# A change to a kernel

A Trainium2 kernel in Tile. Each change is traced through the code before it is run; then its result is given, and at the end why.

## The inputs

From the reference program:

~~~python
D_MODEL = 1024
BATCH = 1
SEQ = 512
DEPTH = 1
GRID_W = 64
CTX_LEN = 256
ATTN_HEADS = 8
ATTN_KV_HEADS = 2
ATTN_GROUP = ATTN_HEADS // ATTN_KV_HEADS
ATTN_HEAD_DIM = 64
WINDOW = 128
ATTN_BLOCK = 128
ROPE_BASE = 10000.0
DN_HEADS = 4
DN_HEAD_DIM = 128
DN_CONV = 5
DN_CHUNK = 64
ATTN_Q_W = ATTN_HEADS * ATTN_HEAD_DIM
ATTN_KV_W = ATTN_KV_HEADS * ATTN_HEAD_DIM
DN_W = DN_HEADS * DN_HEAD_DIM
MIX_W = ATTN_Q_W + DN_W
D_IN = ATTN_Q_W + 2 * ATTN_KV_W + 4 * DN_W + 4 * DN_HEADS
IN_SPLITS = (ATTN_Q_W, ATTN_Q_W + ATTN_KV_W, ATTN_Q_W + 2 * ATTN_KV_W,
             ATTN_Q_W + 2 * ATTN_KV_W + 3 * DN_W, ATTN_Q_W + 2 * ATTN_KV_W + 4 * DN_W)
PEER_HEADS = 8
PEER_N_KEYS = 128
PEER_EXPERTS = PEER_N_KEYS ** 2
PEER_KEY_HALF = 128
PEER_TOPK = 16
PEER_BLOCK = 128
DEEPNORM_ALPHA = (2 * DEPTH) ** 0.25
DEEPNORM_BETA = (8 * DEPTH) ** -0.25
LN_EPS = 1e-6
NEG_INF = -1e30
kernel_name = "hybrid_swa_gdn_peer_dit_layer"
_drawn_inputs = setup_inputs
def setup_inputs(seed: int = 0) -> dict:
    key = jax.random.key(seed)
    ks = jax.random.split(key, 22)
    d = D_MODEL
    def nrm(k, shape, s):
        return jax.random.normal(k, shape, jnp.float32) * s
    dt = jnp.exp(jax.random.uniform(ks[9], (DEPTH, 2, DN_HEADS), jnp.float32,
                                    minval=math.log(1e-3), maxval=math.log(1e-1)))
    return {
        "x": nrm(ks[0], (BATCH, SEQ, d), 1.0),
        "c": nrm(ks[1], (BATCH, d), 1.0),
        "ctx": nrm(ks[2], (BATCH, CTX_LEN, d), 1.0),
        "c_ctx": nrm(ks[3], (d,), 1.0),
        "w_ada": nrm(ks[4], (DEPTH, d, 6 * d), d ** -0.5),
        "b_ada": nrm(ks[5], (DEPTH, 6 * d), 0.02),
        "w_in": nrm(ks[6], (DEPTH, d, D_IN), d ** -0.5),
        "conv_w": nrm(ks[7], (DEPTH, DN_CONV, 3 * DN_W), DN_CONV ** -0.5),
        "a_log": jnp.log(jax.random.uniform(ks[8], (DEPTH, 2, DN_HEADS), jnp.float32,
                                            minval=1.0, maxval=16.0)),
        "dt_bias": dt + jnp.log(-jnp.expm1(-dt)),
        "sink": nrm(ks[10], (DEPTH, ATTN_HEADS), 0.5),
        "dn_norm_w": 1.0 + nrm(ks[11], (DEPTH, DN_HEAD_DIM), 0.02),
        "w_out": nrm(ks[12], (DEPTH, MIX_W, d), MIX_W ** -0.5 * DEEPNORM_BETA),
        "ln1_g": 1.0 + nrm(ks[13], (DEPTH, d), 0.02),
        "ln1_b": nrm(ks[14], (DEPTH, d), 0.02),
        "peer_wq": nrm(ks[15], (DEPTH, d, PEER_HEADS * 2 * PEER_KEY_HALF), d ** -0.5),
        "peer_sub_keys": nrm(ks[16], (DEPTH, 2, PEER_N_KEYS, PEER_KEY_HALF), PEER_KEY_HALF ** -0.5),
        "peer_u": nrm(ks[17], (DEPTH, PEER_EXPERTS, d), d ** -0.5),
        "peer_v": nrm(ks[18], (DEPTH, PEER_EXPERTS, d), DEEPNORM_BETA),
        "ln2_g": 1.0 + nrm(ks[19], (DEPTH, d), 0.02),
        "ln2_b": nrm(ks[20], (DEPTH, d), 0.02),
    }
def setup_inputs(seed=0):
    import zlib
    import numpy as np
    out = dict(_drawn_inputs(seed))
    spreads = {}
    factors = {'sink': 8.0, 'dn_norm_w': 4.209, 'ln2_g': 2.84, 'ln2_b': 2.949}
    for name, (base, spread) in spreads.items():
        noise = np.random.default_rng([zlib.crc32(name.encode()), seed]).standard_normal(out[name].shape)
        drawn = base * np.exp(spread * noise) if base else spread * noise
        out[name] = jnp.asarray(drawn.astype(out[name].dtype))
    for name, factor in factors.items():
        out[name] = (out[name] * factor).astype(out[name].dtype)
    return out
~~~

## The kernel

This version passes the check below. Parts that the changes do not touch are left out, as marked.

~~~python
import numpy as np
import concourse.bass as bass
import concourse.tile as tile
from concourse import mybir
import concourse._compat as _compat
def _warn_once_fixed(msg, *args, **kwargs):
    kwargs.pop("level", None)
_compat.warn_once_per_call_stack = _warn_once_fixed
_compat.log.warn_once_per_call_stack = _warn_once_fixed
F32 = mybir.dt.float32
F16 = mybir.dt.float16
BF16 = mybir.dt.bfloat16
I32 = mybir.dt.int32
U32 = mybir.dt.uint32
AF = mybir.ActivationFunctionType
OP = mybir.AluOpType
AX = mybir.AxisListType
D = 1024
T = 512
TC = 256
TA = T + TC
KT = D // 128
ALPHA = 2.0 ** 0.25
EPS = 1e-6
NEG = -1e30
WS = 64.0
PASS = ((0, 0), (0, 1), (1, 0))
C_IDENT, C_TRI, C_NGC, C_NGS, C_RPERM, C_ONES, C_BAND = 0, 1, 3, 5, 7, 8, 9
NC128 = 11
KB = 256
class Ev:
    def __init__(self):
        self.t = None
class Res:
    def __init__(self, items=()):
        self.q = [(0.0, n, i) for n, i in enumerate(items)]
        self.n = len(self.q)
    def give(self, t, item):
        self.n += 1
        self.q.append((t, self.n, item))
        self.q.sort(key=lambda e: e[:2])
class _Task:
    __slots__ = ("gen", "prio", "ready", "join", "pend")
    def __init__(self, gen, prio, ready):
        self.gen, self.prio, self.ready, self.join, self.pend = gen, prio, ready, 0.0, None
class Driver:
    LAT = 0.13
    def __init__(self):
        self.free = dict.fromkeys(("PE", "DVE", "ACT", "POOL", "DMA"), 0.0)
        self.ready, self.blocked = [], []
    def add(self, gen, prio=0.0, at=0.0):
        t = _Task(gen, prio, at)
        self._advance(t, None)
    def _try(self, t):
        p = t.pend
        if isinstance(p, Ev):
            if p.t is None:
                return False, None
            t.ready = max(t.ready, p.t)
# ... lines 60 to 67 left out
    def _advance(self, t, val):
        while True:
            try:
                s = t.gen.send(val)
# ... lines 72 to 74 left out
            if isinstance(s, Ev) or s[0] == "get":
                t.pend = s
                ok, val = self._try(t)
                if not ok:
                    self.blocked.append(t)
                    return
# ... lines 81 to 85 left out
            elif s[0] == "join":
                t.ready = max(t.ready, t.join)
            elif s[0] == "spawn":
                self.add(s[1], s[2], max(t.ready, t.join))
            else:
# ... lines 91 to 93 left out
    def run(self):
        while self.ready or self.blocked:
            moved = True
            while moved:
                moved = False
                for t in sorted(self.blocked, key=lambda t: t.prio):
                    ok, val = self._try(t)
                    if ok:
# ... lines 102 to 104 left out
                        break
            if not self.ready:
                if self.blocked:
                    raise RuntimeError("emission is stuck: " + str([t.gen.__name__ for t in self.blocked][:20]))
                return
            starts = [max(t.ready, self.free[t.pend[0]]) for t in self.ready]
# ... lines 111 to 123 left out
def get(res, n=1):
    return ("get", res, n)
def put(res, *items):
    return ("put", res) + items
def p16(n, m=1):
    return ("PE", m * max(0.027, n / 2400.0 + 0.0025))
def p32(n, m=1):
    return ("PE", m * max(0.214, n * 0.858 / 512))
def ptr32(m):
    return ("PE", 0.109 * m)
def dv(n, p=0, x=1):
    return ("DVE", 0.068 + n * 1.042e-3 / x + 0.062 * p)
def ac(n, p=0, sb=0):
    return ("ACT", 0.051 + 0.042 * sb + n * 0.833e-3 + 0.093 * p)
def pl(n):
    return ("POOL", 0.1 + 2.2e-3 * n)
def dm(nbytes):
    return ("DMA", nbytes / 360e3)
def later(step):
    return step + ("a",)
def layer(tc, io, dbg=None):
    nc = tc.nc
    V, A, G, PE = nc.vector, nc.scalar, nc.gpsimd, nc.tensor
    dbg = dbg or {}
    drv = Driver()
    sync = nc.sync
    def mm(out, l, r, start, stop):
        PE.matmul(out, lhsT=l, rhs=r, start=start, stop=stop, skip_group_check=True)
    apool = tc.tile_pool(name="arena", bufs=1)
    ppool = tc.tile_pool(name="psum", bufs=1, space=bass.MemoryType.PSUM)
    dpool = tc.tile_pool(name="scratch", bufs=1, space=bass.MemoryType.DRAM)
    with apool as ap_, ppool as pp_, dpool as dp_, tc.manual_schedule():
        _body(tc, nc, V, A, G, PE, io, dbg, drv, sync, mm, ap_, pp_, dp_)
def _body(tc, nc, V, A, G, PE, io, dbg, drv, sync, mm, ap_, pp_, dp_):
    ARENA = int(207.5 * KB)
    arena = ap_.tile([128, ARENA], F32, name="arena")
    banks = [pp_.tile([128, 512], F32, name=f"bank{i}") for i in range(8)]
    modrow = dp_.tile([4, D], F32, name="modrow")
    def reg(kb, shape, dt=F32):
        n = int(np.prod(shape))
        o = int(round(kb * KB))
        words = n if dt != F16 and dt != BF16 else (n + 1) // 2
        assert o + words <= ARENA, (kb, shape)
        a = arena[:, o:o + words]
        if dt != F32:
            a = a.bitcast(dt)
        if len(shape) == 1:
            return a
        names = "abcd"[:len(shape)]
        return a.rearrange(f"p ({' '.join(names)}) -> p {' '.join(names)}",
                           **{c: s for c, s in zip(names[1:], shape[1:])})
    class Bump:
        def __init__(self, kb, end):
            self.o, self.end = kb, end
        def __call__(self, shape, dt=F32):
            r = reg(self.o, shape, dt)
            w = int(np.prod(shape)) * (2 if dt in (F16, BF16) else 4)
            self.o += ((w + 31) // 32 * 32) / 1024.0
            assert self.o <= self.end + 1e-9, (self.o, self.end)
            return r
    def bk(b, shape, dt=F32):
        a = b if dt == F32 else b.bitcast(dt)
        n = int(np.prod(shape))
        a = a[:, 0:n]
        if len(shape) == 1:
            return a
        names = "abc"[:len(shape)]
        return a.rearrange(f"p ({' '.join(names)}) -> p {' '.join(names)}",
                           **{c: s for c, s in zip(names[1:], shape[1:])})
    def bc(ap, *shape):
        return ap.to_broadcast([128] + list(shape))
    def b4(ap):
        return ap[:, None, :].to_broadcast([128, 4, 128])
    def dump(name, ap):
        if name in dbg:
            sync.dma_start(dbg[name], ap)
    C = Bump(0, 17)
# ... lines 201 to 225 left out
    B = Bump(17, 69)
# ... lines 227 to 231 left out
    B = Bump(69, 101)
# ... lines 233 to 238 left out
    B = Bump(69, 101)
# ... lines 240 to 264 left out
    def unit(*kbs):
        return [reg(kb, [4, 128]) for kb in kbs]
    def solve_slot(kb, ky, kz):
        return dict(a16=reg(kb, [4, 128], F16), p=reg(kb + 1, [4, 128], F16), y=reg(ky, [4, 128], F16),
                    z=reg(kz, [4, 128], F16), z32=reg(kb, [4, 128]))
# ... lines 270 to 311 left out
    def t_const0():
        yield dm(8000)
        sync.dma_start(cc, io["cc"])
        yield ac(16)
        A.activation(sT, cc, AF.Silu)
        yield ("set", ev_c0)
    def t_pads():
        for _, _, r in list(raws.q):
            for o in (0, 514, 772):
                yield pl(2)
                G.memset(r[:, o:o + 2], 0.0)
    def t_const1():
        yield dm(128 * NC128 * 512)
        sync.dma_start(cst, io["cst"])
        yield dm(8192)
        sync.dma_start(bA[0:2], io["b_ada"][None, 0:2048].to_broadcast([2, 2048]))
        yield ("set", ev_c1)
# ... lines 329 to 365 left out
    def t_rstd():
        for t in range(6):
            yield ev_xs[t]
        yield from rsqrt(var6, rst6, tmp6)
        yield dv(6)
        V.scalar_tensor_tensor(nmr6, mean6, -1.0, rst6, op0=OP.mult, op1=OP.mult)
        yield ("set", ev_rstd)
    def ada_load(ct, hf, slot):
        yield dm(128 * 8192)
        sync.dma_start(slot, io["w_ada"][ct, :, hf * 4:hf * 4 + 4])
    def t_ada1():
        yield ev_c0
        evs = {}
        def load(ct, hf):
            s = yield get(ada_first)
            yield from ada_load(ct, hf, s)
            evs[ct, hf][1] = s
            yield ("set", evs[ct, hf][0])
# ... lines 384 to 386 left out
        for ct in range(4):
            for hf in range(2):
                yield ("spawn", load(ct, hf), 1 + 0.01 * (ct * 2 + hf))
        for ct in range(4):
            b = yield get(obk)
# ... lines 392 to 419 left out
    def t_ada2():
        yield ev_hT
        evs = {}
        def load(ct, hf):
            s = yield get(ada)
            yield from ada_load(4 + ct, hf, s)
            evs[ct, hf][1] = s
            yield ("set", evs[ct, hf][0])
        for ct in range(8):
            for hf in range(2):
                evs[ct, hf] = [Ev(), None]
                yield ("spawn", load(ct, hf), AD2 + 0.01 * (ct * 2 + hf))
        for ct in range(8):
            yield dm(2048)
# ... lines 434 to 500 left out
    NW = 21
    evD, evW, Wt, Wst = [Ev() for _ in range(NW)], [Ev() for _ in range(NW)], {}, {}
    ev_w0 = Ev()
    def t_w0():
        yield ev_mod
        yield dm(128 * KT * 144 * 4)
        sync.dma_start(w0, io["w_in0"])
        yield ac(KT * 144, 0, 1)
        A.activation(w0h[0], w0, AF.Copy, scale=WS)
        yield dv(KT * 144)
        V.scalar_tensor_tensor(w0h[1], w0, WS, w0h[0], op0=OP.mult, op1=OP.subtract)
        yield ("set", ev_w0)
    def t_wdma():
        for ti in range(NW):
            s = yield get(wst)
            yield dm(128 * 4096)
            sync.dma_start(s, io["w_int"][ti])
            Wst[ti] = s
            yield ("set", evD[ti])
    def t_wsplit():
        for ti in range(NW):
            yield evD[ti]
            hl = yield get(whl)
            s = Wst[ti]
            yield ac(1024, 0, 1)
            A.activation(hl[0], s, AF.Copy, scale=WS)
            yield dv(1024)
            V.scalar_tensor_tensor(hl[1], s, WS, hl[0], op0=OP.mult, op1=OP.subtract)
            yield put(wst, s)
            Wt[ti] = hl
            yield ("set", evW[ti])
# ... lines 532 to 561 left out
    def t_gates():
        yield ev_c2
        yield ac(8, 0, 1)
        A.activation(ea, gpar[:, 0], AF.Exp)
        yield ev_gb
        yield dv(48)
        V.tensor_scalar(u[:, :, 0:8], gb[:, :, 0:8], -1.0, None, op0=OP.mult)
        yield dv(48)
        V.tensor_tensor(u[:, :, 8:16], gb[:, :, 8:16], bc(gpar[:, 1:2], 6, 8), op=OP.add)
        yield dv(96)
        V.scalar_tensor_tensor(u2, u, -1.0, u, op0=OP.mult, op1=OP.min)
        yield ac(96, 0, 1)
        A.activation(u2, u2, AF.Exp)
        yield ac(96, 0, 1)
        A.activation(u2, u2, AF.Ln, bias=1.0)
        yield dv(96)
        V.scalar_tensor_tensor(u2, u, 0.0, u2, op0=OP.max, op1=OP.add)
        for d in range(2):
            yield later(dv(24))
            V.tensor_scalar(lb[:, d], u2[:, :, d * 4:d * 4 + 4], -1.0, None, op0=OP.mult)
            yield later(dv(24))
            V.scalar_tensor_tensor(gg[:, d], u2[:, :, 8 + d * 4:12 + d * 4], -1.0,
                                   bc(ea[:, None, d * 4:d * 4 + 4], 6, 4), op0=OP.mult, op1=OP.mult)
        yield ("join",)
        b = yield get(tr)
        gps = bk(b, [4, 24])
        yield p32(24, 4)
        for d in range(2):
            mm(gps[:, d], tri[d], gg[:, d], True, True)
            mm(gps[:, 2 + d], cst[:, C_ONES], gg[:, d], True, True)
        fl = "p d c h -> p d (c h)"
        yield dv(48)
        V.tensor_scalar(ngam.rearrange(fl, d=2), gps[:, 0:2], -1.0, None, op0=OP.mult)
        yield later(ac(48))
        A.activation(egt.rearrange(fl, d=2), gps[:, 2:4], AF.Exp)
        yield dv(48)
        V.tensor_tensor(kds.rearrange(fl, d=2), gps[:, 2:4], ngam.rearrange(fl, d=2), op=OP.add)
        yield ("join",)
        yield put(tr, b)
        yield later(dv(48))
        V.tensor_tensor(nbg, ngam, lb, op=OP.add)
        yield ac(48, 0, 1)
        A.activation(kds, kds, AF.Exp)
        yield ac(48, 0, 1)
        A.activation(beta, lb, AF.Exp)
        yield ("join",)
        yield ("set", ev_gate)
    def proj_mm(ti, b, o, n):
        wh = Wt[ti]
        ps = b[:, :n]
        for k0 in (0, 3, 6):
            ks = range(k0, min(k0 + 3, KT))
            if ti < 3:
                for k in ks:
                    yield ev_hk[k][1 if o else 0]
            yield p16(n, 3 * len(ks))
            for k in ks:
                for m, (i, j) in enumerate(PASS):
                    mm(ps, wh[j][:, k], hhl[i][:, k, o:o + n], k == 0 and m == 0, k == KT - 1 and m == 2)
# ... lines 621 to 626 left out
    def t_qkv(kind, h, ti):
# ... lines 628 to 634 left out
        yield from proj_mm(ti, pl_, 0, T)
        if not lat_only:
            yield later(ac(T))
            A.activation(raw[:, 2:514], pl_, AF.Copy, scale=1.0 / WS)
# ... lines 639 to 717 left out
    def t_cs():
        yield ev_mod
        yield dm(128 * 4096)
        sync.dma_start(cs, io["cossin"])
        yield ("set", ev_cs)
    ev_kz = Ev()
    ev_qa = [Ev() for _ in range(4)]
    def rope(raw, b2):
        yield ("PE", 0.858)
        mm(b2, cst[:, C_RPERM], raw, True, True)
        t2 = yield get(raws)
        yield dv(T)
        V.tensor_tensor(t2[:, 0:T], b2, cs[:, 1], op=OP.mult)
        yield pl(T)
        G.tensor_tensor(raw, raw, cs[:, 0], op=OP.mult)
        yield dv(T)
        V.tensor_tensor(raw, raw, t2[:, 0:T], op=OP.add)
        yield put(raws, t2)
    def t_ka():
# ... lines 737 to 751 left out
        yield put(pj, pl_, pc_)
        b2 = yield get(tr)
        yield from rope(acc[:, 0:T], b2)
        yield put(tr, b2)
        for s in range(2):
            z = slice((1 - s) * 64, (2 - s) * 64)
# ... lines 758 to 768 left out
    def t_qa(t):
# ... lines 770 to 781 left out
        yield put(pj, b)
        b2 = yield get(tr)
        yield from rope(acc[:, 0:T], b2)
        yield put(tr, b2)
        yield ac(T, 0, 1)
        A.activation(qhl[0][:, t], acc[:, 0:T], AF.Copy)
# ... lines 788 to 794 left out
    def t_z(t):
        ti = 17 + t
        yield evW[ti]
        yield ev_proj[ti - 1]
        b = yield get(pj)
        yield from proj_mm(ti, b, 0, T)
        yield put(whl, Wt[ti])
        yield ("set", ev_proj[ti])
        yield ac(T)
        A.activation(zs[:, t], b, AF.Silu, scale=1.0 / WS)
        yield put(pj, b)
        yield ("set", ev_z[t])
# ... lines 807 to 824 left out
    def t_prep(s, d):
# ... lines 826 to 835 left out
        at, keb, kd, pt, qe = un
        b, b2 = yield get(gp4, 2)
        g1, kk = bk(b, [4, 128]), bk(b2, [4, 128])
        def mask(i, last):
            mm(g1, identb, bandb[:, None, i].to_broadcast([128, 4, 128]), False, last)
# ... lines 841 to 862 left out
        V.tensor_tensor(at, at, kk, op=OP.mult)
        yield put(gp4, b2)
        yield pl(512)
        G.tensor_tensor(at, at, b4(ident), op=OP.add)
        if lat:
            for h in range(4):
                yield ev_q[h]
            yield later(pl(512))
            G.tensor_tensor(qe, keb, qhT[:, :, cols], op=OP.mult)
        yield later(ac(512, 0, 1))
        A.activation(sv["a16"], at, AF.Copy)
        y, z = sv["y"], sv["z"]
        yield dv(512)
        V.tensor_tensor(y, at, b4(m16[:, (1 - d) * 7]), op=OP.mult)
        yield ("join",)
        yield later(pl(512))
        G.tensor_tensor(keb, keb, khT[:, :, cols], op=OP.mult)
        yield later(pl(512))
        G.tensor_tensor(kd, k_tm[:, c], bc(kds[:, d, c, :, None], 4, 128), op=OP.mult)
        b = yield get(gp4)
        zp = bk(b, [4, 128], F16)
        yield p16(128, 4)
        for h in range(4):
            PE.transpose(zp[:, h], y[:, h], ident16)
        yield ac(512)
        A.activation(z, zp, AF.Copy)
        yield put(gp4, b)
        if lat:
            b = yield get(gp4)
            kq = bk(b, [4, 128])
            yield p32(128, 4)
            for h in range(4):
                mm(kq[:, h], khT[:, h, cols], qhT[:, h, cols], True, True)
            yield later(dv(512))
            V.tensor_tensor(pt, pt, kq, op=OP.mult)
            yield put(gp4, b)
        p = sv["p"]
        for l in range(1, 7):
            b, b2 = (yield get(gp4, 2)) if l < 6 else ((yield get(gp4)), None)
            tp = bk(b, [4, 128])
            yield p16(128, 4)
            for h in range(4):
                mm(tp[:, h], sv["a16"][:, h], z[:, h], True, True)
            yield dv(512)
            V.tensor_tensor(p, tp, b4(m16[:, d * 7 + l]), op=OP.mult)
            yield p16(128, 4)
            for h in range(4):
                mm(tp[:, h], y[:, h], p[:, h], True, True)
            if l < 6:
                yp = bk(b2, [4, 128])
                yield later(ac(512))
                A.activation(z, tp, AF.Copy)
                yield p16(128, 4)
                for h in range(4):
                    mm(yp[:, h], p[:, h], y[:, h], True, True)
                yield ac(512)
                A.activation(y, yp, AF.Copy)
                yield ("join",)
                yield put(gp4, b, b2)
            else:
                yield ac(512)
                A.activation(z, tp, AF.Copy)
                yp = bk(b, [4, 128], F16)
                yield p16(128, 4)
                for h in range(4):
                    PE.transpose(yp[:, h], z[:, h], ident16)
                yield later(ac(512))
                A.activation(y, yp, AF.Copy)
                yield dv(512, 0, 2)
                V.tensor_copy(sv["z32"], z)
                yield ("join",)
                yield put(gp4, b)
        b = yield get(gp4)
        ep = bk(b, [4, 128])
        yield p32(128, 4)
        for h in range(4):
            mm(ep[:, h], at[:, h], sv["z32"][:, h], True, True)
        yield dv(512)
        V.scalar_tensor_tensor(z, ep, -1024.0, b4(c1024), op0=OP.mult, op1=OP.add)
        yield p16(128, 4)
        for h in range(4):
            mm(ep[:, h], z[:, h], y[:, h], True, True)
        yield dv(512)
        V.scalar_tensor_tensor(at, ep, 1.0 / 1024.0, y, op0=OP.mult, op1=OP.add)
# ... lines 947 to 955 left out
    def t_chain(d):
# ... lines 957 to 959 left out
        S = None
        for s in range(6):
# ... lines 962 to 967 left out
            ps = bk(b, [4, 128])
            if S is None:
                r = v_tm[:, c]
            else:
# ... lines 972 to 988 left out
            if s < 5:
                if S is not None:
                    yield later(pl(512))
                    G.tensor_tensor(Sn, S, bc(egt[:, d, c, :, None], 4, 128), op=OP.mult)
# ... lines 993 to 997 left out
                yield ("join",)
                if S is None:
                    yield dv(512)
                    V.tensor_copy(Sn, ps)
# ... lines 1002 to 1025 left out
            S = Sn
        yield ("set", ev_chain[d])
    gsl = Res([gtb])
    def put_mix(k0, c, src):
        hi, lo = mix[c]
        yield ac(512)
        A.activation(hi[:, k0:k0 + 4], src, AF.Copy)
        yield dv(512)
        V.tensor_tensor(lo[:, k0:k0 + 4], src, hi[:, k0:k0 + 4], op=OP.subtract)
# ... lines 1035 to 1063 left out
    def t_attn(i):
# ... lines 1065 to 1073 left out
        ob = bk(obb, [8, 64])
        sc = yield get(sm4)
        nm = sc[:, 0:8]
        den = sc[:, 8:24].rearrange("p (a h) -> p a h", a=2)
        es = sc[:, 24:32]
        dd = sc[:, 32:40]
        mx = sc[:, 40:56].rearrange("p (a h) -> p a h", a=2)
        if nk == 2:
            yield pl(8)
# ... lines 1083 to 1086 left out
        def stream(s):
            for t in range(4):
# ... lines 1089 to 1118 left out
                P = yield get(Pslots)
# ... lines 1120 to 1129 left out
                PT = yield get(PTslots)
# ... lines 1131 to 1156 left out
            if left[0] == 0:
                yield ("set", done)
        yield ("spawn", stream(0), 11 + 0.1 * i)
        yield ("spawn", stream(1), 11 + 0.1 * i)
        yield done
        yield dv(8)
# ... lines 1163 to 1173 left out
        yield put(obk, obb)
        yield put(sm4, sc)
        b = yield get(at3)
        ps = bk(b, [4, 128])
# ... lines 1178 to 1193 left out
    SLOT = {1: 0, 2: 1, 0: 2, 3: 3}
    TILE = {v: k for k, v in SLOT.items()}
    x1d = dp_.tile([T, D], F32, name="x1d")
    h2d = dp_.tile([T, D], F32, name="h2d")
    ev_wo, ev_rows = Ev(), Ev()
    ev_h2 = [Ev() for _ in range(4)]
    def t_wo():
        yield ev_attall
        evs = []
        def load(hf, k0):
            s = yield get(wost)
            yield dm(128 * 4096)
            sync.dma_start(s, io["w_out"][hf, :, k0:k0 + 2])
            yield ac(1024, 0, 1)
            A.activation(wo[hf][0][:, k0:k0 + 2], s, AF.Copy, scale=WS)
            yield dv(1024)
            V.scalar_tensor_tensor(wo[hf][1][:, k0:k0 + 2], s, WS, wo[hf][0][:, k0:k0 + 2], op0=OP.mult,
                                   op1=OP.subtract)
            yield put(wost, s)
            yield ("set", evs[hf * 4 + k0 // 2])
        for hf in range(2):
            for k0 in range(0, KT, 2):
                evs.append(Ev())
                yield ("spawn", load(hf, k0), 10.6 + 0.1 * hf + 0.01 * k0)
        for e in evs:
            yield e
# ... lines 1220 to 1239 left out
    def normalize(dst, src):
        w, r, a = yield get(sm, 3)
        yield from stats(src, w[:, 0:1], w[:, 1:2])
        yield from rsqrt(w[:, 1:2], r[:, 0:1], a[:, 0:1])
        yield dv(1)
        V.scalar_tensor_tensor(w[:, 2:3], w[:, 0:1], -1.0, r[:, 0:1], op0=OP.mult, op1=OP.mult)
        yield ac(D, 2, 1)
        A.activation(dst, src, AF.Identity, scale=r[:, 0:1], bias=w[:, 2:3])
        yield put(sm, w, r, a)
    ev_x1 = [Ev() for _ in range(4)]
    def t_out(t):
# ... lines 1251 to 1257 left out
        tm = yield get(tms)
        b2 = yield get(gp4, 2)
        for hf in range(2):
            ps = b2[hf]
            for k0 in range(0, KT, 2):
                yield p16(512, 6)
# ... lines 1264 to 1269 left out
        yield ("join",)
        yield put(gp4, *b2)
        yield dv(D)
        V.scalar_tensor_tensor(tm, x, ALPHA, tm, op0=OP.mult, op1=OP.add)
# ... lines 1274 to 1354 left out
def _peer(nc, V, A, G, PE, io, dbg, drv, sync, mm, reg, bk, bc, Bump, gp4, at3, obk, h2hl, h2d, x1d, modrow, dp_,
          normalize, sm, cst, ident, TILE, ev_h2, ev_gdn, ev_attall, ev_wo, stats, rsqrt):
    ND = 384
    NE = 128
    NCH = ND // 16
    US, GS = 64.0, 16.0
    GSLOT = 3
    wd = dp_.tile([128, NCH, 128, 16], F32, name="wd")
# ... lines 1363 to 1369 left out
    stop = [reg(186.5 + 2 * s, [16, 16]) for s in range(4)]
    itop = [reg(187.5 + 2 * s, [16, 16]).bitcast(U32) for s in range(4)]
    def tkset(kb):
        Q = Bump(kb, kb + 12)
        e, f = Q([1024]), Q([640])
        return dict(pa=e[:, 0:640].bitcast(U32).rearrange("p (a h k) -> p a h k", a=5, h=8),
                    eq=e.bitcast(F16).rearrange("p (i k h) -> p i k h", i=16, k=16),
                    cand=f[:, 0:512].rearrange("p (h i) -> p h i", h=8),
                    pf=f.rearrange("p (a h k) -> p a h k", a=5, h=8),
                    best=Q([8, 16]), pos=Q([8, 16]).bitcast(U32), posf=Q([8, 16]), ab=Q([2, 8, 16]), ab16=Q([2, 16, 8], F16),
                    itf=Q([2, 16, 8], F16), ii=Q([3, 16, 8]))
    tks = Res([])
    tks_late = [tkset(37), tkset(85)]
    gidx = reg(5.5, [128]).bitcast(I32)
    ggate = reg(6, [128])
    gact = reg(6.5, [128])
    iota16 = reg(0.5, [16, 16, 8], F16)
    h2g = reg(170.5, [D])
    scr = reg(152.5, [D], BF16)
    ya = [reg(37 + 4 * i, [D]) for i in range(2)]
    grow = Res([reg(69 + 4 * i, [D]) for i in range(4)])
    ust = Res([reg(17 + 4 * i, [KT, 128]) for i in range(3)])
    uhl = Res([(reg(29 + 4 * i, [KT, 128], F16), reg(31 + 4 * i, [KT, 128], F16)) for i in range(2)])
    ohs = Res([[reg(101 + 12 * i + 4 * j, [128, 16], F16) for j in range(3)] for i in range(2)])
    wbs = Res([reg(125 + 8 * i, [128, 16]) for i in range(2)])
    pTs = Res([[reg(141 + 0.25 * (4 * i + j), [128], F16) for j in range(4)] for i in range(2)])
    iota = reg(143, [128, 16], F16)
    vst = Res([reg(101 + 4 * i, [D]) for i in range(3)])
    vhl = Res([(reg(113 + 4 * i, [D], F16), reg(115 + 4 * i, [D], F16)) for i in range(2)])
    wrs = Res([reg(121 + 12 * i, [NCH, 8, 16]) for i in range(2)])
    ghl = Res([(reg(145 + 1.5 * i, [ND], F16), reg(145.75 + 1.5 * i, [ND], F16)) for i in range(2)])
    acts = Res([])
    def actr(kb, n):
        return [reg(kb + 1.5 * i, [ND]) for i in range(n)]
    acts0 = actr(194.5, 8) + actr(97, 2) + actr(148, 3)
    actsq = actr(49, 13)
    acts1 = actr(186.5, 4) + actr(174.5, 2)
    acts2 = actr(178.5, 5) + actr(192.5, 1) + actr(45, 2) + actr(85, 8)
    frows = {n: reg(69 + 4 * i, [D]) for i, n in enumerate(("gt2", "ln2_g", "ln2_b"))}
    fx = [reg(kb, [D]) for kb in (81, 49, 53, 57)]
    fy = [ya[1], reg(61, [D]), reg(65, [D]), ya[0]]
    wqb = wvb = gp4
    ub = Res([])
    ev_mem0, ev_mem1 = Ev(), Ev()
    ev_h2all = Ev()
    def t_mem():
        for c in range(4):
            yield ev_gdn[c]
        yield ev_attall
        yield ("set", ev_mem0)
        for t in range(4):
            yield ev_h2[t]
        yield ("set", ev_h2all)
        yield put(tks, *tks_late)
        yield put(acts, *acts0)
        bs = yield get(gp4, 2)
        yield put(ub, *bs)
        yield ("set", ev_mem1)
    evQ, Qd, Qw = [Ev() for _ in range(16)], {}, {}
    evQd = [Ev() for _ in range(16)]
    def t_qload():
        yield ev_mem0
        yield dm(128 * 1024)
        sync.dma_start(subk, io["subkT"])
        yield dm(8192)
        sync.dma_start(iota16, io["iota16"])
        for hx in range(16):
            s = yield get(qst)
            yield dm(128 * 4096)
            sync.dma_start(s, io["wq"][hx])
            Qd[hx] = s
            yield ("set", evQd[hx])
    def t_qsplit():
        for hx in range(16):
            yield evQd[hx]
            hl = yield get(qhl)
            yield ac(1024, 0, 1)
            A.activation(hl[0], Qd[hx], AF.Copy, scale=WS)
            yield dv(1024)
            V.scalar_tensor_tensor(hl[1], Qd[hx], WS, hl[0], op0=OP.mult, op1=OP.subtract)
            yield put(qst, Qd[hx])
            Qw[hx] = hl
            yield ("set", evQ[hx])
    top_left = [16] * 4
    ev_top = [Ev() for _ in range(4)]
# ... lines 1455 to 1457 left out
    def t_q(pr):
        for s in (2 * pr, 2 * pr + 1):
            yield ev_h2[TILE[s]]
        cols = slice(pr * 256, pr * 256 + 256)
        for hx in range(16):
            yield evQ[hx]
            b = yield get(wqb)
            for k0 in range(0, KT, 2):
                yield p16(256, 6)
                for k in range(k0, k0 + 2):
                    for n, (i, j) in enumerate(PASS):
                        mm(b[:, 0:256], Qw[hx][j][:, k], h2hl[i][:, k, cols], k == 0 and n == 0, k == KT - 1 and n == 2)
            hl_left[hx] -= 1
            if hl_left[hx] == 0:
                yield put(qhl, Qw[hx])
            yield ("spawn", t_score(hx, pr, b), 60)
        if pr:
            yield ev_mem1
            yield put(acts, *actsq)
    def t_score(hx, pr, b):
        q = yield get(qTs)
        yield ac(256)
        A.activation(q, bk(b, [2, 128]), AF.Copy, scale=1.0 / WS)
        yield put(wqb, b)
        b = yield get(wqb)
        ps = bk(b, [2, 128])
        yield p32(128, 2)
        for s in range(2):
            mm(ps[:, s], q[:, s], subk[:, hx % 2], True, True)
        yield put(qTs, q)
        for s in (2 * pr + 1, 2 * pr):
            sc = yield get(scs[s])
            yield ac(128)
            A.activation(sc, ps[:, s % 2], AF.Copy)
            yield ("spawn", t_top(hx, s, sc), 61 + 0.2 * s if s != GSLOT else 74.5)
        yield put(wqb, b)
        q_left[0] -= 1
        if q_left[0] == 0:
            yield ("set", ev_qdone)
    def t_top(hx, s, sc):
        row, v, i = sc, stop[s][:, hx], itop[s][:, hx]
        yield dv(128)
        V.max(v[:, 0:8], row)
        yield dv(128)
        V.max_index(i[:, 0:8], v[:, 0:8], row)
        yield dv(128)
        V.match_replace(row, v[:, 0:8], row, -3.0e38)
        yield dv(128)
        V.max(v[:, 8:16], row)
        yield dv(128)
        V.max_index(i[:, 8:16], v[:, 8:16], row)
        yield put(scs[s], sc)
        top_left[s] -= 1
        if top_left[s] == 0:
            yield ("set", ev_top[s])
    ev_pair = [Ev() for _ in range(4)]
    pairs = {}
    def t_slot(s):
        yield ev_top[s]
        k = yield get(tks)
        st = stop[s].rearrange("p (h x) k -> p h x k", x=2)
        s0, s1 = st[:, :, 0], st[:, :, 1]
        cand, best, pos = k["cand"], k["best"], k["pos"]
        yield later(dv(256))
        V.tensor_copy(k["itf"], itop[s].rearrange("p (h x) k -> p x k h", x=2))
        yield later(dv(128))
        V.tensor_tensor(cand[:, :, 0:16], bc(s0[:, :, 0:1], 8, 16), s1, op=OP.add)
        yield later(dv(192))
        V.tensor_tensor(cand[:, :, 16:40].rearrange("p h (a b) -> p h a b", b=8), bc(s0[:, :, 1:4, None], 8, 3, 8),
# ... lines 1527 to 1574 left out
        def hk(ap):
            return ap.rearrange("p h k -> p k h")
# ... lines 1577 to 1605 left out
        yield put(sm, w)
        if s == GSLOT:
            yield dv(128)
            V.scalar_tensor_tensor(gidx, ii[:, 0].rearrange("p k h -> p (k h)"), 128.0,
                                   ii[:, 1].rearrange("p k h -> p (k h)"), op0=OP.mult, op1=OP.add)
            yield dv(128)
            V.tensor_copy(ggate, g.rearrange("p k h -> p (k h)"))
            yield put(tks, k)
        pairs[s] = k
        yield ("set", ev_pair[s])
    ev_wd = [Ev() for _ in range(NCH)]
    ev_wall = Ev()
    w_left = [3]
    def t_gates(s):
        yield ev_pair[s]
        yield ev_qdone
        yield ev_iota
# ... lines 1623 to 1627 left out
        for n in range(3):
            PE.transpose(ps[:, n], ii[:, n].rearrange("p k h -> p (k h)"), ident)
        yield put(tks, k)
        pT = yield get(pTs)
        for n in range(2):
# ... lines 1633 to 1645 left out
            def col(i):
                return bc(pT[i][:, None, tk], 128, 16)
# ... lines 1648 to 1661 left out
                for j in range(4):
                    tok = q * 4 + j
                    mm(ps[:, j], oh[0][:, :, tok], oh[1][:, :, tok], j == 0, False)
                    mm(ps[:, j], oh[0][:, :, tok], oh[2][:, :, tok], False, j == 3)
                yield later(ac(512))
                A.activation(wb[:, :, q * 4:q * 4 + 4], ps.rearrange("p t i -> p i t"), AF.Copy, scale=GS / 1024.0)
                yield put(wvb, b)
            yield put(ohs, oh)
            yield ("join",)
            yield dm(128 * 8192)
            sync.dma_start(wd[:, s * 8 + n], wb)
            yield put(wbs, wb)
            left[0] -= 1
            if left[0] == 0:
                yield ("set", done)
        for n in range(8):
            yield ("spawn", chunk(n), 70 + s)
        yield done
        yield put(pTs, pT)
        yield ("set", ev_gated[s])
        w_left[0] -= 1
        if w_left[0] == 0:
            yield ("set", ev_wall)
    ev_iota = Ev()
    ev_gated = [Ev() for _ in range(3)]
    def t_iota():
        yield ev_qdone
        yield ev_mem1
        yield dm(128 * 4096)
        sync.dma_start(iota, io["iota"])
        yield ("set", ev_iota)
        for s in range(3):
            yield ev_pair[s]
        yield put(acts, *acts1)
        yield ev_pair[3]
        for s in range(3):
            yield ev_gated[s]
        yield put(acts, *acts2)
    evUd, evU, evA = [Ev() for _ in range(NE)], [Ev() for _ in range(NE)], [Ev() for _ in range(NE)]
    evVd, evV, evG = [Ev() for _ in range(NE)], [Ev() for _ in range(NE)], [Ev() for _ in range(NE)]
    Ud, Uw, Aw, Vd, Vw, Gw, Wr = {}, {}, {}, {}, {}, {}, {}
    evWr = [Ev() for _ in range(NE // 8)]
    wr_left = [8] * (NE // 8)
    def t_uload():
        yield ev_h2all
        for e in range(NE):
            s = yield get(ust)
            yield dm(128 * 4096)
            sync.dma_start(s, io["peer_ut"][e])
            Ud[e] = s
            yield ("set", evUd[e])
    def t_usplit():
        for e in range(NE):
            yield evUd[e]
            hl = yield get(uhl)
            yield ac(1024, 0, 1)
            A.activation(hl[0], Ud[e], AF.Copy, scale=US)
            yield dv(1024)
            V.scalar_tensor_tensor(hl[1], Ud[e], US, hl[0], op0=OP.mult, op1=OP.subtract)
            yield put(ust, Ud[e])
            Uw[e] = hl
            yield ("set", evU[e])
    def t_u():
        for e in range(NE):
            a = yield get(acts)
            Aw[e] = a
            yield evU[e]
            b = yield get(ub)
            for k0 in range(0, KT, 2):
                yield p16(ND, 6)
                for k in range(k0, k0 + 2):
                    for n, (i, j) in enumerate(PASS):
                        mm(b[:, 0:ND], Uw[e][j][:, k], h2hl[i][:, k, 0:ND], k == 0 and n == 0, k == KT - 1 and n == 2)
            yield put(uhl, Uw[e])
            yield ("spawn", t_act(e, b), 80)
        yield ("set", ev_udone)
    ev_udone, ev_gall = Ev(), Ev()
    def t_act(e, b):
        yield ac(ND)
        A.activation(Aw[e], b[:, 0:ND], AF.Gelu, scale=1.0 / US)
        yield put(ub, b)
        yield ("set", evA[e])
    vv = io["peer_v"].rearrange("(a b) d -> a b d", b=128)
    def t_vload():
        yield ev_wall
        for e in range(NE):
            s = yield get(vst)
            yield dm(128 * 4096)
            sync.dma_start(s, vv[:, e])
            Vd[e] = s
            yield ("set", evVd[e])
    def t_wread():
        yield ev_wall
        for w in range(NE // 8):
            s = yield get(wrs)
            yield dm(128 * 12288)
            sync.dma_start(s, wd[:, :, w * 8:w * 8 + 8])
            Wr[w] = s
            yield ("set", evWr[w])
    def t_vsplit():
        for e in range(NE):
            yield evVd[e]
            hl = yield get(vhl)
            yield ac(1024, 0, 1)
            A.activation(hl[0], Vd[e], AF.Copy)
            yield dv(1024)
            V.tensor_tensor(hl[1], Vd[e], hl[0], op=OP.subtract)
            yield put(vst, Vd[e])
            Vw[e] = hl
            yield ("set", evV[e])
    def t_g():
        for e in range(NE):
            w = e // 8
            yield evWr[w]
            yield evA[e]
            g = yield get(ghl)
            a = Aw[e]
            a3 = a.rearrange("p (c t) -> p c t", t=16)
            yield dv(ND)
            V.tensor_tensor(a3, a3, Wr[w][:, :, e % 8], op=OP.mult)
            wr_left[w] -= 1
            if wr_left[w] == 0:
                yield put(wrs, Wr[w])
            yield ac(ND, 0, 1)
            A.activation(g[0], a, AF.Copy)
            yield dv(ND)
            V.tensor_tensor(g[1], a, g[0], op=OP.subtract)
            yield put(acts, a)
            Gw[e] = g
            yield ("set", evG[e])
    ev_y = [Ev() for _ in range(4)]
    ybank = {}
    def t_v():
        yield ev_wall
        bs = yield get(wvb, 5)
        bs.append((yield get(obk)))
        for i, b in enumerate(bs):
            ybank[i // 2, i % 2] = b
        def product(e, s):
            yield p16(512, 6)
            for n, (i, j) in enumerate(PASS):
                for hf in range(2):
                    mm(ybank[s, hf], Gw[e][i][:, s * 128:(s + 1) * 128], Vw[e][j][:, hf * 512:(hf + 1) * 512],
                       e == 0 and n == 0, e == NE - 1 and n == 2)
        for e in range(NE - TAIL):
            yield evG[e]
            yield evV[e]
            for s in range(3):
                yield from product(e, s)
            yield put(ghl, Gw[e])
            yield put(vhl, Vw[e])
        for s in range(3):
            for e in range(NE - TAIL, NE):
                yield evG[e]
                yield evV[e]
                yield from product(e, s)
            yield ("set", ev_y[s])
    TAIL = 6
    def t_tailmem():
        yield ev_udone
        yield put(vhl, *[(reg(17 + 4 * i, [D], F16), reg(19 + 4 * i, [D], F16)) for i in range(TAIL - 2)])
        for i in range(TAIL - 2):
            a = yield get(acts)
            g = a.bitcast(F16)
            yield put(ghl, (g[:, 0:ND], g[:, ND:2 * ND]))
        for e in range(NE):
            yield evG[e]
        yield ("set", ev_gall)
    ev_gu, ev_ga, ev_gv = Ev(), Ev(), Ev()
    def t_gather():
        yield ev_pair[GSLOT]
        yield ev_mem1
        t = TILE[GSLOT]
        yield dm(128 * 4096)
        sync.dma_start(h2g, h2d[t * 128:(t + 1) * 128, :])
        for name in ("peer_u", "peer_v"):
            for p in range(128):
                n = p + (128 if name == "peer_v" else 0)
                if n > 4:
                    yield evG[(n - 4) * 2 // 5 if n < 206 else 81 + (n - 206) * 9 // 10]
                r = yield get(grow)
                yield pl(450)
                G.indirect_dma_start(out=r, out_offset=None, in_=io[name],
                                     in_offset=bass.IndirectOffsetOnAxis(ap=gidx[:, p:p + 1], axis=0))
                yield ("spawn", (t_gu if name == "peer_u" else t_gv)(p, r), 78)
    gu_left = [128]
    gv_left = [128]
    def t_gu(p, r):
        yield dm(128 * 4096)
        yield dv(1024, 1)
        V.scalar_tensor_tensor(scr, r, 1.0, h2g, op0=OP.mult, op1=OP.mult, accum_out=gact[:, p:p + 1])
        yield put(grow, r)
        gu_left[0] -= 1
        if gu_left[0] == 0:
            yield ac(128, 0, 1)
            A.activation(gact, gact, AF.Gelu)
            yield dv(128)
            V.tensor_tensor(gact, gact, ggate, op=OP.mult)
            yield ("set", ev_ga)
# ... lines 1861 to 1880 left out
    def t_frows():
        yield ev_gv
        yield dm(128 * 4096)
        sync.dma_start(frows["gt2"], modrow[3][None, :].to_broadcast([128, D]))
        for n in ("ln2_g", "ln2_b"):
            yield dm(128 * 4096)
            sync.dma_start(frows[n], io[n][None, :].to_broadcast([128, D]))
        yield ac(D, 0, 1)
        A.activation(frows["gt2"], frows["gt2"], AF.Copy, scale=1.0 / GS)
        yield ("set", ev_fr)
    def t_final(s):
        t = TILE[s]
        x, y = fx[s], fy[s]
        yield ev_fr
        if s != GSLOT:
            yield ev_gall
        yield dm(128 * 4096)
        sync.dma_start(x, x1d[t * 128:(t + 1) * 128, :])
        yield ac(D, 0, 1)
        A.activation(x, x, AF.Copy, scale=ALPHA)
        if s == GSLOT:
            yield dv(1024)
            V.scalar_tensor_tensor(y, y, GS, frows["gt2"], op0=OP.mult, op1=OP.mult)
        else:
            yield ev_y[s]
            for hf in range(2):
                sl = slice(hf * 512, (hf + 1) * 512)
                yield later(dv(512))
                V.tensor_tensor(y[:, sl], ybank[s, hf], frows["gt2"][:, sl], op=OP.mult)
        yield ("join",)
        yield dv(1024)
        V.tensor_tensor(y, x, y, op=OP.add)
        w, r, a = yield get(sm, 3)
        yield from stats(y, w[:, 0:1], w[:, 1:2])
        yield from rsqrt(w[:, 1:2], r[:, 0:1], a[:, 0:1])
        yield dv(1024, 1)
        V.scalar_tensor_tensor(x, y, w[:, 0:1], frows["ln2_g"], op0=OP.subtract, op1=OP.mult)
        yield dv(1024, 1)
        V.scalar_tensor_tensor(x, x, r[:, 0:1], frows["ln2_b"], op0=OP.mult, op1=OP.add)
        yield dm(128 * 4096)
        sync.dma_start(io["out"][t * 128:(t + 1) * 128, :], x)
        yield put(sm, w, r, a)
    drv.add(t_tailmem(), 70)
    drv.add(t_mem(), 0)
    drv.add(t_qload(), 18)
    drv.add(t_qsplit(), 18)
    for pr in range(2):
        drv.add(t_q(pr), 60 + 0.1 * pr)
    for s in range(4):
        drv.add(t_slot(s), 61.1 + 0.2 * s if s != GSLOT else 74.6)
    drv.add(t_iota(), 60)
    for s in range(3):
        drv.add(t_gates(s), 70 + s)
    drv.add(t_uload(), 74)
    drv.add(t_usplit(), 60.5)
    drv.add(t_u(), 80.9)
    drv.add(t_wread(), 73)
    drv.add(t_vload(), 73)
    drv.add(t_vsplit(), 75)
    drv.add(t_g(), 75)
    drv.add(t_v(), 81)
    drv.add(t_gather(), 77)
    drv.add(t_frows(), 90)
    for s in range(4):
        drv.add(t_final(s), 91 + s)
def _constants():
    i = np.arange(128)
    r, c = i[:, None], i[None, :]
    f = np.float32
    cst = np.zeros((128, NC128, 128), f)
    cst[:, C_IDENT] = np.eye(128)
    cst[:, C_TRI] = c >= r
    cst[:, C_TRI + 1] = c <= r
    cst[:, C_NGC] = np.where(c >= r, 0, NEG)
    cst[:, C_NGC + 1] = np.where(c <= r, 0, NEG)
    cst[:, C_NGS] = np.where(c > r, 0, NEG)
    cst[:, C_NGS + 1] = np.where(c < r, 0, NEG)
    for m in range(128):
        if m % 32 < 16:
            cst[m + 16, C_RPERM, m] = -1.0
        else:
            cst[m - 16, C_RPERM, m] = 1.0
    cst[:, C_ONES] = 1.0
    cst[:, C_BAND] = np.where(c >= r, 0, NEG)
# ... lines 1965 to 2019 left out
def kernel(**inputs):
# ... lines 2021 to 2024 left out
    for name, a in _layout(inputs).items():
        arrays[f"in_{name}"] = a
        io[name] = nc.dram_tensor(f"in_{name}", a.shape, mybir.dt.from_np(a.dtype), kind="ExternalInput").ap()
    io["out"] = nc.dram_tensor("out_x", (T, D), F32, kind="ExternalOutput").ap()
# ... lines 2029 to 2033 left out
~~~

## The check

Each version is built for the chip and then run in the instruction-level simulator with its race detector on. The run must end, and the outputs must be finite and agree with the reference within bounds. A version can fail by a data race, a semaphore race, a deadlock, NaN or inf, wrong values, a read of memory that it has not written, or a refusal by the build. The simulator fills memory that was never written with NaN and refuses most reads of bytes that still belong to an earlier tile. Tile gives a tile its slot at its first write; tiles of one tag take their slots in the order in which the code first writes them, while other ready work may be reordered; a deadlock over slots is found when the kernel is built.

## Change 1, to the kernel above

~~~diff
--- before.py
+++ after.py
@@ -898,7 +898,7 @@
             yield put(gp4, b)
         p = sv["p"]
         for l in range(1, 7):
-            b, b2 = (yield get(gp4, 2)) if l < 6 else ((yield get(gp4)), None)
+            b = yield get(gp4)
             tp = bk(b, [4, 128])
             yield p16(128, 4)
             for h in range(4):
@@ -909,6 +909,7 @@
             for h in range(4):
                 mm(tp[:, h], y[:, h], p[:, h], True, True)
             if l < 6:
+                b2 = yield get(gp4)
                 yp = bk(b2, [4, 128])
                 yield later(ac(512))
                 A.activation(z, tp, AF.Copy)
@@ -1401,10 +1402,10 @@
     acts = Res([])
     def actr(kb, n):
         return [reg(kb + 1.5 * i, [ND]) for i in range(n)]
-    acts0 = actr(194.5, 8) + actr(97, 2) + actr(148, 3)
+    acts0 = actr(194.5, 8) + actr(97, 2) + actr(148, 3) + actr(7, 4)
     actsq = actr(49, 13)
     acts1 = actr(186.5, 4) + actr(174.5, 2)
-    acts2 = actr(178.5, 5) + actr(192.5, 1) + actr(45, 2) + actr(85, 8)
+    acts2 = actr(178.5, 5) + actr(192.5, 1) + actr(45, 2)
     frows = {n: reg(69 + 4 * i, [D]) for i, n in enumerate(("gt2", "ln2_g", "ln2_b"))}
     fx = [reg(kb, [D]) for kb in (81, 49, 53, 57)]
     fy = [ya[1], reg(61, [D]), reg(65, [D]), ya[0]]
@@ -1489,7 +1490,7 @@
             sc = yield get(scs[s])
             yield ac(128)
             A.activation(sc, ps[:, s % 2], AF.Copy)
-            yield ("spawn", t_top(hx, s, sc), 61 + 0.2 * s if s != GSLOT else 74.5)
+            yield ("spawn", t_top(hx, s, sc), 61 + 0.2 * s if s != GSLOT else 75.5)
         yield put(wqb, b)
         q_left[0] -= 1
         if q_left[0] == 0:
@@ -1693,9 +1694,12 @@
         for s in range(3):
             yield ev_pair[s]
         yield put(acts, *acts1)
-        yield ev_pair[3]
         for s in range(3):
             yield ev_gated[s]
+        yield get(tks, 2)
+        yield put(acts, *actr(85, 8))
+        yield put(tks, tks_late[0])
+        yield ev_pair[3]
         yield put(acts, *acts2)
     evUd, evU, evA = [Ev() for _ in range(NE)], [Ev() for _ in range(NE)], [Ev() for _ in range(NE)]
     evVd, evV, evG = [Ev() for _ in range(NE)], [Ev() for _ in range(NE)], [Ev() for _ in range(NE)]
@@ -1927,7 +1931,7 @@
     for pr in range(2):
         drv.add(t_q(pr), 60 + 0.1 * pr)
     for s in range(4):
-        drv.add(t_slot(s), 61.1 + 0.2 * s if s != GSLOT else 74.6)
+        drv.add(t_slot(s), 61.1 + 0.2 * s if s != GSLOT else 75.6)
     drv.add(t_iota(), 60)
     for s in range(3):
         drv.add(t_gates(s), 70 + s)
~~~

### Trace

1. Hunks in order.
- `t_prep`: the atomic `get(gp4, 2)` becomes one `get(gp4)`, with a second inside `if l < 6`. PSUM banks of `gp4`.
- `acts0` gains `actr(7, 4)` (7 to 13 KiB); `acts2` loses `actr(85, 8)`.
- `t_top` and `t_slot` priorities for slot 3 go from 74.5/74.6 to 75.5/75.6.
- `t_iota`: after the three `ev_gated`, it takes both `tks`, gives `actr(85, 8)`, returns `tks_late[0]`, and only then waits for `ev_pair[3]` and gives `acts2`.

2. Bank hunk: values. For l=1, `tp` in `b` takes the first product, DVE reads it into `p`, and `tp` takes the second. Then `b2` is obtained, ACT copies `tp` to `z`, PE writes `yp`, ACT copies `yp` to `y`, and after the join both banks go back. l=3 and l=5 are the same. At l=6 only `b` is used, with `yp = bk(b, [4, 128], F16)` after `z` has been copied out. No use of `b2` precedes its get.

3. Bank hunk: can the emission stick? Each prep now holds one bank while asking for another. If every `gp4` bank is held by a prep at that point, `run` raises "emission is stuck". The bank count of `gp4` and the number of solve slots are on left-out lines, so this stays open as a possibility and carries no verdict.

4. `actr(7, 4)`. Sizes: ND=384 fp32 is 1.5 KiB, so the entries are 7-8.5, 8.5-10, 10-11.5 and 11.5-13. Printed neighbours: `iota16` 0.5-4.5, `gidx` 5.5-6, `ggate` 6-6.5, `gact` 6.5-7. None overlaps. They are given in `t_mem` only after `ev_gdn`, `ev_attall` and all `ev_h2`. The owners inside `Bump(0, 17)`, and the place of `sm`, are left out; nothing is concluded there.

5. `t_iota` and `tks`. `tks` holds two sets, 37-49 and 85-97. Slots 0 to 2 return theirs in `t_gates` before `ev_gated`. If slot 3 holds one, it finishes with `yield put(tks, k)` without needing `acts`, so `get(tks, 2)` succeeds. If slot 3 has not started, it gets `tks_late[0]` afterwards. `actr(85, 8)` is exactly 85-97, the set withdrawn. `actr(45, 2)` lies in 37-49 and is still given after `ev_pair[3]`. No wait cycle appears: `t_g` and `t_v` do not need slot 3. The priority changes alter only emission order.

6. Pool size. Previously `acts` received 13+13+6+16 = 48 entries. Now it receives 17+13+6+8+8 = 52. `Res.give` sorts entries by the time they were given; `_try`'s taking line is left out, but the sorted queue points to earliest first. `t_g` returns entries in order of e. So the pool rotates, and the entry met by a given get depends on the total. Does any later code depend on which entry that is?

7. `t_tailmem` waits `ev_udone` (after 128 gets by `t_u`), then makes four more: gets number 128 to 131, whose bytes become `ghl` pairs. In the old rotation 128 mod 48 = 32, so these were entries 32 to 35. Order: `acts0` 0-12, `actsq` 13-25, `acts1` 26-31, `acts2` 32 on, namely 178.5, 180, 181.5 and 183 KiB. Nothing in `t_final` touches those.

8. New rotation: 128 mod 52 = 24. Order: `acts0` 0-16, `actsq` 17-29, `acts1` 30-35, then `actr(85, 8)`, then `acts2`. Entries 24 to 27 are `actsq[7..10]`, at 49+1.5*7 = 59.5, then 61, 62.5 and 64, ending at 65.5 KiB. A late `acts2` does not change this while it enters before about the 24th return: if k entries have come back first, get 76 is entry k+(76-52-k) = 24, and get 128 repeats it. Slot 3 has only its DVE scans and selection to finish, so an entry that early is expected.

9. Who else writes 59.5-65.5? `fx = [reg(kb, [D]) for kb in (81, 49, 53, 57)]`: `fx[3]` is 57-61. `fy[1]` is `reg(61, [D])`, 61-65, and `fy[2]` is 65-69. So `fx[3]` covers all of the first tail pair (59.5-61), and `fy[1]` covers the second, third and most of the fourth.

10. Are those pairs still read then? With TAIL=6, `ghl` has two original pairs plus four from the tail. `for e in range(NE - TAIL, NE)` runs for s=0, 1, 2 with no `put(ghl, ...)`, so e=122 to 127 hold all six distinct pairs, the four tail ones included, until the last s=2 product. `product` reads `Gw[e][i][:, s * 128:(s + 1) * 128]` each time.

11. When does the overwrite come? `t_final(3)` has s == GSLOT, skips `ev_gall`, and waits only for `ev_fr`, then emits `sync.dma_start(x, x1d[...])` into 57-61. `ev_fr` follows `ev_gv` and three row loads. The last gather, n=255, waits `evG[81 + 49*9//10]` = `evG[125]`. G[125] needs a `ghl` pair, so it follows the bulk release of about e=119. From there remain e=120 and 121 (3.9 us each) and 18 tail products at `p16(512, 6)`, 1.3 us each: roughly 31 us on PE. The remaining gathers plus four 512 KiB loads and one ACT copy are about a dozen microseconds. `t_gv` is left out, so that figure is an estimate; the printed pacing places `ev_fr` inside the tail.

12. `t_final(1)` is a second case. It waits `ev_fr`, `ev_gall` and `ev_y[1]`, then writes `y` at 61-65 by `V.tensor_tensor`. `ev_y[1]` is set before the six s=2 products, about 8 us of PE work. A DVE write emitted then lands between the s=1 and s=2 reads of the same pairs.

13. Does Tile's ordering save it? It orders accesses as they are emitted. The overwrite waits for earlier reads, and later matmuls wait for the overwrite, so no race is reported. The values read are foreign: fp32 words of `x1` or `y` seen as fp16. Low halves of fp32 words are nearly arbitrary 16-bit patterns, and an all-ones fp16 exponent occurs in about one of 32. Among 128 x 768 halves, many are inf or NaN.

14. They enter `mm(ybank[s, hf], ...)` as stationary values. Each product sums over 128 partitions, so affected output tokens become NaN or inf, and `t_final(2)` at least carries them through `stats` to `out`.

15. Operand legality: `a.bitcast(F16)` on 384 words gives 768 halves, as before; the `V` and `A` forms are unchanged. The other reuse of 85-97 meets only `tkset(85)`, already withdrawn.

16. Weighing. The `tks` handover closes. The bank hold-and-wait and the constant area at 7-13 are open on left-out lines. The strongest finding is the shifted rotation: 52 entries put the tail pairs under `fx[3]` and `fy[1]` while `t_v` still reads them. It rests on earliest-first taking and on `ev_fr` falling inside the tail, both indicated by printed lines. Forecast: non-finite numbers in the expert sum; next likeliest are a pass if the timing misses, then a stuck emission.

Verdict before the run: it produces NaN or inf (chance of passing: 42 in 100).

### Result

The version produced NaN or inf.

~~~text
NonfiniteError: the PE array's copy of I-15649's weights has 274 nan elements, 1.67236328125%
~~~

## Trying a fix

Steps 7 to 14 found it. The 274 NaN elements are 1.672% of a 128 by 128 `Gw` slab, near the 256 expected from foreign fp32 words. The added `actr(7, 4)` shifts gets 126 and 127 into `actsq` too, likely under `fx[3]` before `ev_gall`.

~~~diff
--- before.py
+++ after.py
@@ -1825,6 +1825,10 @@
         yield ev_udone
         yield put(vhl, *[(reg(17 + 4 * i, [D], F16), reg(19 + 4 * i, [D], F16)) for i in range(TAIL - 2)])
-        for i in range(TAIL - 2):
+        found = 0
+        while found < TAIL - 2:
             a = yield get(acts)
+            if any(a is q for q in actsq):
+                continue
+            found += 1
             g = a.bitcast(F16)
             yield put(ghl, (g[:, 0:ND], g[:, ND:2 * ND]))
@@ -1897,6 +1901,5 @@
         x, y = fx[s], fy[s]
         yield ev_fr
-        if s != GSLOT:
-            yield ev_gall
+        yield ev_gall
         yield dm(128 * 4096)
         sync.dma_start(x, x1d[t * 128:(t + 1) * 128, :])
~~~

Tail pairs now come only from entries outside 49 to 68.5 KiB, and `ev_gall` ends every fp32 use of `actsq` before `fx[3]` is filled. Skipped entries have no other taker after `ev_udone`; at least 46 of 52 are back when G[122] needs a pair, so no stall is expected. The remaining risk is an unseen owner of 7 to 13 KiB or of the newly chosen tail bytes, or a second fault hidden by this one. A pass is more likely than not. Chance of passing: 77 in 100.

The patched version passed the check.

The run confirms that the patched version passes; it was not run on a chip. Keeping `actsq` out of the tail pairs cures the traced reuse. The unconditional `ev_gall` was not tested alone; it gives up the overlap of `t_final(3)` with the last `t_g` steps. The tail pairs may wait for six later returns. The forecast's "46 of 52" counts `acts2`, which is given only after `ev_pair[3]`.

## Why change 1 failed

The deciding rule, from the code, is that scratch memory handed on must not be overwritten before its last reader is done. Before the change only the number and order of the pool's entries protected the tail pairs: with 48 entries the four late gets met 178.5–184.5 KiB, if `acts2` was given before the first return. The message names neither the tensor nor the writer: that the weights are a `Gw` slab is inferred from the count and the patched run, and `fx[3]` or `fy[1]` is the likely writer. The result on a chip would be wrong too: the instructions emitted there load the same foreign bytes (not run).

The trace in hindsight. Steps 6 to 13 decided it: 128 mod 52 = 24, against 128 mod 48 = 32. Step 14 followed the damage to `out`; the check stopped sooner, at the weights. Earliest-first taking rested on the left-out `_try`, and the timing of `ev_fr` on the left-out `t_gv`; the message fits both. Emission ended, so step 3's stuck banks did not occur. The patched version keeps the bank and 7–13 KiB changes, which speaks against both doubts in the simulator. Not traced: `acts` entry 22, for e=126, lies partly and entry 23, for e=127, wholly under `fx[3]`; the patched version closes that with `ev_gall`, though no run shows that it ever did harm.

To carry over. When the number or order of buffers changes in a rotating pool whose entries are later kept for another use, recompute which entries those late gets receive, and compare their addresses with every later fixed-address buffer written before their last read.
